# A change to a kernel

A Trainium2 kernel in raw Bass for eight cores. Each change is traced through the code before it is run; then its result is given, and at the end why.

## The inputs

From the reference program:

~~~python
D_MODEL = 1024
BATCH = 1
SEQ = 512
DEPTH = 1
GDN_HEADS = 4
GDN_DK = 64
GDN_DV = 64
GDN_CONV = 4
GDN_CHUNK = 64
MOBA_HEADS = 4
MOBA_HD = 64
MOBA_BLOCK = 256
MOBA_TOPK = 3
MOBA_QCHUNK = 32
MLA_HEADS = 4
MLA_Q_LORA = 192
MLA_KV_LORA = 128
MLA_NOPE = 64
MLA_ROPE = 32
MLA_V = 64
MLA_QBLOCK = 128
ROPE_THETA = 10000.0
S5_GROUP = 16
S5_GROUPS = 16
S5_WIDTH = S5_GROUP * S5_GROUPS
S5_STATE = 64
D_FF = 2816
FFN_CONV = 3
EPS = 1e-6
GDN_W = GDN_HEADS * GDN_DV
MOBA_W = MOBA_HEADS * MOBA_HD
MLA_W = MLA_HEADS * MLA_V
D_MIX = GDN_W + MOBA_W + MLA_W + S5_WIDTH
SPLITS = (GDN_HEADS * GDN_DK, GDN_HEADS * GDN_DK, GDN_W, GDN_W, GDN_HEADS, GDN_HEADS,
          MOBA_W, MOBA_W, MOBA_W,
          MLA_Q_LORA, MLA_KV_LORA, MLA_ROPE,
          S5_WIDTH)
N_IN = sum(SPLITS)
kernel_name = 'hymba_style_hybrid_trunk'
~~~

The reference program's inputs, by name, type and shape, before any split over the cores:

~~~text
x: float32 [1, 512, 1024]
norm1_g: float32 [1, 1024]
w_in: float32 [1, 1024, 2408]
gdn_conv_w: float32 [1, 4, 768]
gdn_a_log: float32 [1, 4]
gdn_dt_bias: float32 [1, 4]
gdn_norm_g: float32 [1, 64]
mla_q_norm_g: float32 [1, 192]
mla_w_uq: float32 [1, 192, 384]
mla_kv_norm_g: float32 [1, 128]
mla_w_ukv: float32 [1, 128, 512]
s5_lam_re: float32 [1, 16, 64]
s5_lam_im: float32 [1, 16, 64]
s5_b_re: float32 [1, 16, 64, 16]
s5_b_im: float32 [1, 16, 64, 16]
s5_c_re: float32 [1, 16, 16, 64]
s5_c_im: float32 [1, 16, 16, 64]
s5_d: float32 [1, 16, 16]
s5_log_dt: float32 [1, 16]
s5_glu_w: float32 [1, 256, 256]
s5_glu_b: float32 [1, 256]
w_out: float32 [1, 1024, 1024]
norm2_g: float32 [1, 1024]
ffn_w_up: float32 [1, 1024, 5632]
ffn_conv_w: float32 [1, 3, 5632]
ffn_w_down: float32 [1, 2816, 1024]
final_norm_g: float32 [1024]
~~~

## The kernel

This version passes the check below. Parts that the changes do not touch are left out, as marked.

~~~python
import math
from contextlib import ExitStack
import numpy as np
# ... lines 4 to 17 stand in the diff
HALO = 2
WIN = OWN + HALO
W0 = L - WIN
PAD = WIN
D = 1024
KD = D // P
H = 4
HD = 64
PAIRS = H // 2
CH = 64
NCH = L // CH
QC = 2
QT = QC * CH
# ... lines 31 to 35 left out
ST = G * NS // P
PROBS = 3
BLK = 4
DFF = 2816
JF = DFF // P
UPG = JF // 2
# ... lines 42 to 57 left out
CO, _at = {}, 0
for _n, _w in CONSTS:
    CO[_n] = _at
    _at += _w
CONST_COLS = _at
# ... lines 63 to 69 left out
UNIT = 4 * D
IN_UNITS = 6
U_TOK, U_LATE = 2, 5
U_OUT0 = IN_UNITS
U_UP0 = U_OUT0 + 2
# ... lines 75 to 83 stand in the diff
    def put(name, a):
        c[:a.shape[0], CO[name]:CO[name] + a.shape[1]] = a
    r = np.arange(P)
    j, i = r[:, None] % CH, np.arange(CH)[None, :]
    put("ident", np.eye(P, dtype=np.float32))
# ... lines 89 to 108 left out
    put("ropec", np.tile(np.concatenate([cos, cos]), (4, 1)))
# ... lines 110 to 141 left out
def weight_units(a):
    w_in, u = a["w_in"][0], np.zeros((UNITS, P, UNIT), np.float32)
    def cols(at, n, width=P):
# ... lines 145 to 148 left out
    for at, col, n in ((0, C_KR, 32), (32, C_KR + 16, 16), (48, C_KR, 16), (64, A_A, 4), (96, A_B, 4)):
# ... lines 150 to 170 left out
    up = a["ffn_w_up"][0].reshape(KD, P, 2, UPG, 256)
    u[U_UP0:U_UP0 + UPG] = up.transpose(3, 1, 0, 2, 4).reshape(UPG, P, UNIT)
    down = np.zeros((DPU * (UNITS - U_DOWN0), P, D), np.float32)
# ... lines 174 to 180 left out
def hybrid_core(nc, a):
    ctx = ExitStack()
    with ctx:
        def sb(name, shape, dt=F32):
            return ctx.enter_context(nc.sbuf_tensor(name, shape, dt))
        def sem(name):
            return ctx.enter_context(nc.semaphore(name))
        def sems(name):
            return [sem(f"{name}{p}") for p in range(PAIRS)]
        const = sb("const", [P, CONST_COLS])
# ... lines 191 to 193 left out
        rstd = sb("rstd", [P, L])
        fixed = sb("fixed", [P, 3])
        n1 = sb("n1", [P, KD])
        ones = sb("ones", [P, P])
        ident16 = sb("ident16", [WIN, WIN], BF16)
        mask16 = sb("mask16", [WIN, L], BF16)
        misc = sb("misc", [P, L])
# ... lines 201 to 208 stand in the diff
        GDN = 4 * 2 * L + 3 * L + 2 * 2 * QT
        expg = [sb(f"expg{p}", [P, QT]) for p in range(PAIRS)]
        glast = [sb(f"glast{p}", [P, NCH]) for p in range(PAIRS)]
        onorm = [sb(f"onorm{p}", [P, 2, QC]) for p in range(PAIRS)]
        mok = sb("mok", [P, PAIRS, L])
        moq = sb("moq", [P, PAIRS, WIN])
        mov = sb("mov", [P, BLK, 256])
        utok = sb("utok", [P, BLK, 256])
# ... lines 217 to 223 left out
        S5T = 2 * ST * P
        magz = sb("magz", [P, ST, WIN])
# ... lines 226 to 234 left out
        gate = sb("gate", [P, 2, WIN])
        q96 = sb("q96", [MLA_QK, H, WIN])
        probT = sb("probT", [P, 2, BLK, WIN])
# ... lines 238 to 255 stand in the diff
        for p in range(PAIRS):
            at, b, s = 0, {}, {}
            for n in ("KN", "LT", "KW", "KD"):
                b[n] = gdn[p][:, at:at + 2 * L].rearrange("p (c a i) -> p c a i", c=NCH, a=2)
                at += 2 * L
            for n in ("QD", "ATT"):
                b[n] = gdn[p][:, at:at + 2 * QT].rearrange("p (c a i) -> p c a i", c=QC, a=2)
                at += 2 * QT
            BLOCKED = at
            for n in ("DT", "M1", "U"):
                s[n] = gdn[p][:, at:at + L].rearrange("p (c i) -> p c i", c=NCH)
                at += L
# ... lines 268 to 274 stand in the diff
            stack_of.append(s)
        k0_raw = stack_of[0]["U"].rearrange("p c i -> p (c i)")
        rA, rB = (mov[0:4].rearrange("p b n -> p (b n)")[:, L * n:L * n + L] for n in range(2))
# ... lines 278 to 287 left out
        k96 = late[0:MLA_QK, 0:H * L].rearrange("p (h t) -> p h t", h=H)
        mlav = late[:, H * L:H * L + D].rearrange("p (b n) -> p b n", b=BLK)
# ... lines 290 to 302 stand in the diff
        both_parts = ps[:, 4 * L:8 * L].rearrange("p (h q c a i) -> p h q c a i", h=2, q=PAIRS, c=NCH // 2, a=2)
        beta_k = utok[:].rearrange("p b n -> p (b n)").rearrange("p (c a i) -> p c a i", c=NCH, a=2)
        YT = ps[0:CH, 2 * L:4 * L].rearrange("p (c n) -> p c n", c=NCH)
        WB = ps[:, 2 * L:4 * L]
# ... lines 307 to 313 stand in the diff
        tile_used = [sem(f"tile_used{b}") for b in range(2)]
        act_step, dve_step, pool_step = sem("scalar_step"), sem("vector_step"), sem("pool_step")
        cleared, identity_set, blocks_clear, pad_clear, masks16 = (sem(n) for n in (
            "constants_set", "identity_set", "blocks_cleared", "pad_cleared", "bf16_masks_ready"))
        s_n1, sq_ready, sq_added, gained, raw_used, rms_ps, rstd_ready, h_ready, k0_conv = (sem(n) for n in (
            "gain1_loaded", "squares", "squares_added", "frame_times_gain", "unnormed_used", "square_sums", "rstd_ready",
            "h_ready", "k0_convolved"))
        conv0, silu_done, row_act, row_dve = (sem(n) for n in (
            "conv_first_tap", "silu_done", "rows_by_scalar", "rows_by_vector"))
        qsq, q_ready = sem("q_squares"), sem("q_normed")
        pre_ps, pre_act, pre_dve, late_ps, late_act, late_dve = (sems(n) for n in (
# ... lines 325 to 331 left out
        V_NEW, O_SUMS, O_HALF, O_NORMED, MIXED = range(1, 6)
# ... lines 333 to 343 left out
        (cq_fac, kv_fac, cq_ready, kv_ready, q_copied, krot, kcopy) = (
            sem(n) for n in ("cq_factor", "ckv_factor", "cq_normed", "ckv_normed", "mla_q_copied", "rope_key",
                             "rope_key_copied"))
        sc_ps, sc_max, p_exp, diag_ready, pT_ps, pT_ready, pv_done, attmix = (sem(n) for n in (
            "scores", "scores_max", "prob_exp", "norm_diagonal", "prob_transposed", "probT_ready", "pv_done",
# ... lines 349 to 359 stand in the diff
            return vec[lo:hi, VO[name] + col:VO[name] + col + n]
        ident, istack = C("ident"), C("istack")
        S = lambda k: s5p[:, k, :]
        def blocks(t, c):
            return t[:, c].rearrange("p a i -> p (a i)")
        def flat(t):
            return t.rearrange("p c i -> p (c i)")
        def half(t, e):
            return t[HD * e:HD * e + HD]
        def ps3(b, n=NCH, at=0):
            return bank(b, n * CH, at).rearrange("p (c i) -> p c i", c=n)
        PARTS = {n: 8 for n in ("misc", "k0", "v0", "k1", "v1", "ckv", "mk0", "mk1", "mvA", "mvB", "uA", "uB")}
        PARTS.update(q=2, su=2, zm=4, cq=2)
# ... lines 373 to 382 left out
        slot_of = [u % RING if u < U_UP0 else FFN_SLOTS[(u - U_UP0) % len(FFN_SLOTS)] for u in range(UNITS)]
        turn = [slot_of[:u + 1].count(slot_of[u]) for u in range(UNITS)]
        def loaded(u):
# ... lines 386 to 398 stand in the diff
            out = []
            for name in plan:
                out += [(name.split()[0], int(name.split()[1]))] if " " in name else tile(name)
# ... lines 402 to 406 left out
        def woven(main, fill):
            out, n = [], 0
            for m, step in enumerate(main):
# ... lines 410 to 413 left out
                upto = round(len(fill) * share)
# ... lines 415 to 448 left out
        TN = {n: i for i, n in enumerate(TILES)}
        UNIT_FREE = {0: [done("k1")], 1: [done("ckv")], 2: [done("uB")], 3: [done("su")], 4: [done("zm")],
                     5: [done("mlavB"), (glu_ps, 2)]}
# ... lines 452 to 465 stand in the diff
        wide_free = {}
        last = None
# ... lines 468 to 483 left out
        def _(sp):
# ... lines 485 to 494 left out
            for u in range(1, UNITS):
                for s, n in slot_free(u):
                    sp.wait_ge(s, n)
                if u == U_UP0:
                    sp.wait_ge(krot, 1)
                    sp.dma_start(x2[:], a["window"]).then_inc(s_win, 16)
                pieces = slots[slot_of[u]]
                n = UNIT // len(pieces)
                for i, piece in enumerate(pieces):
                    m = n if u < UNITS - 1 else min(n, D * (JF - DPU * (UNITS - 1 - U_DOWN0)) - n * i)
# ... lines 505 to 515 stand in the diff
            def mm(out, lhsT, rhs, start=True, stop=True):
                return pe.matmul(out, lhsT, rhs, start=start, stop=stop)
            def weights_of(name):
                if name in ("misc", "k0", "v0"):
                    pe.wait_ge(first_loaded[SUB[name][1]], 16)
                elif name in SUB:
                    pe.wait_ge(*loaded(SUB[name][0]))
                elif name in ("mvA", "mvB", "uA", "uB"):
                    pe.wait_ge(*loaded(U_TOK))
            def project(name, i):
# ... lines 526 to 539 left out
                elif name in ("mvA", "mvB", "uA", "uB"):
                    m, k0 = 2 * (name[-1] == "B") + i // 4, 2 * (i % 4)
                    first, col = (P * m, 0) if name[0] == "m" else (P * m - PAD, 256)
# ... lines 543 to 611 left out
            for step, arg in ORDER:
# ... lines 613 to 824 left out
                elif step == "pv":
# ... lines 826 to 839 left out
                    ins.then_inc(pv_done, 1)
            for k in range(KD):
                if k % 4 == 0:
                    pe.wait_ge(x2_ready, k // 4 + 1)
# ... lines 844 to 895 stand in the diff
            def link(ins):
                chain_n[0] += 1
                ins.then_inc(act_step, 1)
                act.wait_ge(act_step, chain_n[0])
# ... lines 900 to 908 left out
            for step, arg in ORDER:
# ... lines 910 to 933 left out
                elif step == "evac":
# ... lines 935 to 939 left out
                        act.wait_ge(*done(name))
# ... lines 941 to 950 stand in the diff
                            act.activation(gq[:, p], bank(b, QT, QW * p + CONV), ACT.Copy,
                                           scale=V("conv", 6 * 3 + p)).then_inc(conv0, 1)
                    elif name == "qss":
                        act.wait_ge(*done(name))
                        link(act.activation(gqs[:].rearrange("p a t -> p (a t)"), bank(b, PAIRS * QT), ACT.Ln,
                                            bias=fixed[:, 0:1]))
                        act.activation(gqs[:].rearrange("p a t -> p (a t)"), gqs[:].rearrange("p a t -> p (a t)"), ACT.Exp,
                                       scale=-0.5, bias=fixed[:, 1:2]).then_inc(free, 1)
# ... lines 959 to 1002 left out
                    elif name in ("mlak0", "mlak1"):
                        for e in range(2):
                            ins = act.activation(k96[0:HD, 2 * int(name[-1]) + e], bank(b)[HD * e:HD * e + HD], ACT.Copy)
                        ins.then_inc(free, 1)
                    elif name in ("mlavA", "mlavB"):
                        m = 2 * (name == "mlavB")
                        act.activation(mlav[:, m:m + 2].rearrange("p m n -> p (m n)"), bank(b), ACT.Copy).then_inc(free, 1)
                elif step == "silu":
# ... lines 1011 to 1013 left out
                    if name == "k0":
# ... lines 1015 to 1021 stand in the diff
                        act.activation(gqs[:].rearrange("p a t -> p (a t)"), t, ACT.Square).then_inc(qsq, 1)
                elif step == "rows" and arg == 0:
                    act.wait_ge(*used("misc"))
                    act.activation(rA, misc[64:68, :], ACT.Identity, bias=V("dtb", lo=64, hi=68)).then_inc(row_act, 1)
                    act.activation(rC, misc[96:100, :], ACT.Tanh, scale=0.5).then_inc(row_act, 1)
# ... lines 1027 to 1031 left out
                    act.activation(rB, rB, ACT.Ln, bias=fixed[0:4, 2:3]).then_inc(row_act, 1)
                elif step == "rows":
                    act.wait_ge(row_dve, 2)
                    act.activation(rB, rows[0:4, :], ACT.Exp).then_inc(row_act, 1)
                    act.activation(rows[96:100, :], rD, ACT.Exp).then_inc(row_act, 1)
                elif step == "gnorm":
                    p = arg
                    t = flat(stack_of[p]["U"])
# ... lines 1040 to 1046 stand in the diff
                elif step == "gates":
                    p = arg
                    b, s = blocks_of[p], stack_of[p]
                    act.wait_ge(pre_ps[p], GAMMA)
                    act.activation(glast[p][:], ps3(6 + p)[:, :, CH - 1], ACT.Exp).then_inc(pre_act[p], 1)
# ... lines 1052 to 1058 stand in the diff
                    act.activation(flat(s["DT"]), flat(s["DT"]), ACT.Exp).then_inc(pre_act[p], 1)
                elif step in ("m1", "yt"):
# ... lines 1061 to 1064 left out
                elif step == "guw":
# ... lines 1066 to 1068 left out
                    act.activation(blocks_of[p]["W"].rearrange("p c a i -> p (c a i)"), WB, ACT.Copy,
                                   scale=-1.0).then_inc(late_act[p], 1)
# ... lines 1071 to 1099 left out
                elif step == "score":
# ... lines 1101 to 1107 left out
                    act.activation(prob[u % PROBS], bank(6 + u % 2)[0:WIN], ACT.Exp, bias=smx[:, 1, u:u + 1], scale=SCALE[m],
                                   accum_out=smx[:, 2, u:u + 1]).then_inc(p_exp, 1)
                elif step == "pt":
                    u = arg
                    if u >= 2:
                        act.wait_ge(pv_done, u - 1)
                    act.wait_ge(pT_ps, u + 1)
                    act.activation(probT[:, u % 2].rearrange("p k q -> p (k q)"), bank(0, BLK * WIN),
                                   ACT.Copy).then_inc(pT_ready, 1)
                elif step == "pv" and arg % 2:
# ... lines 1118 to 1185 stand in the diff
            def link(ins):
                chain_n[0] += 1
                ins.then_inc(dve_step, 1)
                dve.wait_ge(dve_step, chain_n[0])
            def taps(dst, b, at, col, name):
                for tap, back in ((2, 1), (1, 2), (0, 3)):
                    n = dst.shape[1]
                    skip = max(0, back - at)
                    src = k0_raw[:, 0:n - skip] if name == "k0" else bank(b, n - skip, at + skip - back)
                    ins = dve.scalar_tensor_tensor(dst[:, skip:], src,
                                                   V("conv", 6 * tap + col), dst[:, skip:], ALU.mult, ALU.add)
                    if back < 3:
                        link(ins)
                return ins
# ... lines 1200 to 1203 left out
            for step, arg in ORDER:
# ... lines 1205 to 1267 left out
                elif step == "evac":
                    name = arg
                    b, free = tile_bank(name), used(name)[0]
                    if name == "misc":
                        dve.wait_ge(*done(name))
                        dve.wait_ge(rstd_ready, 1)
                        dve.tensor_tensor(misc[:], bank(b), rstd[:], ALU.mult).then_inc(free, 1)
                    elif name == "k0":
                        dve.wait_ge(*done(name))
                        dve.tensor_tensor(k0_raw, bank(b), rstd[:], ALU.mult).then_inc(free, 1)
                        dve.wait_ge(*used(name))
# ... lines 1279 to 1290 stand in the diff
                        for p in range(PAIRS):
                            ins = taps(gq[:, p], b, QW * p + CONV, p, name)
                        ins.then_inc(free, 1)
                    elif name == "qss":
                        dve.wait_ge(*used(name))
                        dve.tensor_tensor(gq[:], gq[:], gqs[:], ALU.mult).then_inc(q_ready, 1)
# ... lines 1297 to 1302 left out
                        dve.tensor_tensor(r1, bank(b, WIN, 2 * WIN), C("ropec", WIN, off=W0), ALU.mult)
# ... lines 1304 to 1308 left out
                        dve.tensor_tensor(ropet[0:32, 0], misc[0:32], C("ropec", hi=32), ALU.mult)
                        link(dve.tensor_tensor(ropet[0:32, 1], misc[32:64], C("ropes", lo=32, hi=64), ALU.mult))
                        dve.tensor_tensor(k96[HD:MLA_QK, 0], ropet[0:32, 0], ropet[0:32, 1], ALU.add).then_inc(krot, 1)
                elif step == "rows" and arg == 0:
# ... lines 1313 to 1321 left out
                    dve.tensor_tensor(rD.rearrange("p (c i) -> p c i", c=NCH),
                                      gam[:, :, CH - 1:CH].broadcast_to([4, NCH, CH]), gam, ALU.subtract).then_inc(row_dve, 1)
                elif step == "rows":
                    dve.wait_ge(row_act, 5)
                    dve.tensor_tensor(rows[64:68, :], rC, rB, ALU.mult).then_inc(row_dve, 1)
                elif step == "gates":
# ... lines 1328 to 1334 stand in the diff
                    link(dve.tensor_tensor(s["DT"], ps3(6 + p), tokc(0, p), ALU.subtract))
                    dve.scalar_tensor_tensor(s["DT"], s["DT"], 0.0, C("dmask").unsqueeze(1).broadcast_to([P, NCH, CH]),
                                             ALU.min, ALU.add).then_inc(pre_dve[p], 1)
                    dve.wait_ge(pre_dve[p], K_NORMED)
                    dve.wait_ge(pre_ps[p], BETA)
# ... lines 1340 to 1346 stand in the diff
                    b, s = blocks_of[p], stack_of[p]
                    dve.wait_ge(pre_ps[p], KK)
                    dve.wait_ge(pre_act[p], DECAY)
# ... lines 1350 to 1353 left out
                    ins.then_inc(pre_dve[p], 1)
# ... lines 1355 to 1370 left out
                    dve.tensor_tensor(stack_of[p]["U"], ps3(4 + p), tokc(1, p), ALU.mult).then_inc(pre_dve[p], 1)
# ... lines 1372 to 1392 left out
                        dve.tensor_copy(s["state"][:, 1], kv).then_inc(state_ready[p], 1)
                    else:
                        dve.wait_ge(state_ready[p], c)
                        dve.scalar_tensor_tensor(s["state"][:, c + 1], s["state"][:, c], glast[p][:, c:c + 1], kv,
                                                 ALU.mult, ALU.add).then_inc(state_ready[p], 1)
# ... lines 1398 to 1476 left out
                elif step == "diag":
                    u = arg
                    dve.wait_ge(p_exp, u + 1)
                    if u >= PROBS:
                        dve.wait_ge(pT_ps, u - PROBS + 1)
# ... lines 1482 to 1546 stand in the diff
            def link(ins):
                chain_n[0] += 1
                ins.then_inc(pool_step, 1)
                pool.wait_ge(pool_step, chain_n[0])
# ... lines 1551 to 1553 left out
            pool.memset(fixed[:, 0:1], EPS).then_inc(cleared, 1)
# ... lines 1555 to 1567 left out
            for step, arg in ORDER:
                if step == "s5tab":
# ... lines 1570 to 1575 left out
                    for l in range(7):
                        n = 1 << l
                        lo, up = slice(P - n, P), slice(P - 2 * n, P - n)
# ... lines 1579 to 1609 left out
                elif step == "gv":
# ... lines 1611 to 1617 stand in the diff
                elif step == "horner":
# ... lines 1619 to 1640 left out
                elif step == "bu" and arg:
# ... lines 1642 to 1652 left out
                    pool.tensor_tensor(rot4[:, 1, :, 0], rot4[:, 1, :, 0], x0[:, 4], ALU.add).then_inc(rot_sum, 1)
                elif step == "scan":
                    pool.wait_ge(unrot, 1)
                    pool.tensor_tensor(prod[:, 0], prod[:, 0], prod[:, 1], ALU.add).then_inc(xs_ready, 1)
                    pool.tensor_tensor(prod[:, 2], prod[:, 2], prod[:, 3], ALU.subtract).then_inc(xs_ready, 1)
                elif step == "evac" and arg == "mlaq":
                    pool.wait_ge(xs_ready, 2)
                    pool.wait_ge(krot, 1)
# ... lines 1661 to 1670 stand in the diff
    from concourse.bass_utils import run_bass_kernel_spmd as _run
    a = {n: _np.asarray(inputs[n]) for n in _INS}
    nc = _bacc.Bacc("TRN2", target_bir_lowering=False, num_devices=1)
    shared = {"weights": weight_units(a), "vectors": vectors(a), "gain": _np.ascontiguousarray(a["final_norm_g"][None, :])}
    x = _np.concatenate([_np.zeros((L - OWN, D), _np.float32), a["x"][0]])
    maps = []
    for core in range(CORES):
# ... lines 1678 to 1685 left out
~~~

## The check

Each version is built for the chip and then run in the instruction-level simulator with its race detector on. The run must end, and the outputs must be finite and agree with the reference within bounds. A version can fail by a data race, a semaphore race, a deadlock, NaN or inf, wrong values, a read of memory that it has not written, or a refusal by the build. The simulator fills memory that was never written with NaN and refuses most reads of bytes that still belong to an earlier tile.

## Change 1, to the kernel above

~~~diff
--- before.py
+++ after.py
@@ -4,14 +4,13 @@
 import concourse.bass as bass
 from concourse import mybir
 F32 = mybir.dt.float32
-F32R = mybir.dt.float32r
 BF16 = mybir.dt.bfloat16
 ALU = mybir.AluOpType
 ACT = mybir.ActivationFunctionType
 AX = mybir.AxisListType
 CORES = 8
 RING = 3
-SPLIT = 5
+FFN_COLS = 66
 P = 128
 L = 512
 OWN = L // CORES
@@ -75,9 +74,7 @@
 U_DOWN0 = U_UP0 + UPG
 DPU = 4
 UNITS = U_DOWN0 + -(-JF // DPU)
-TAIL = 3
 WARM = 3
-QUANTA = DPU * UPG + JF
 WUQ, WUKV, WGLU = 2 * D, 3 * D, 3 * D + 512
 def constants(core):
     c = np.zeros((P, CONST_COLS), np.float32)
@@ -201,8 +198,8 @@
         rows = sb("rows", [P, L])
         tok = sb("tok", [P, NCH, 4, 2])
         aneg = sb("aneg", [P, 1])
-        gk = [sb(f"gk{p}", [P, L]) for p in range(PAIRS)]
-        gv = [sb(f"gv{p}", [P, L]) for p in range(PAIRS)]
+        gkv = sb("gkv", [P, 4, L])
+        gk, gv = ([gkv[:, 2 * j + p, :] for p in range(PAIRS)] for j in range(2))
         gq = sb("gq", [P, PAIRS, QT])
         gqs = sb("gqs", [P, PAIRS, QT])
         gz = sb("gz", [P, PAIRS, WIN])
@@ -238,18 +235,17 @@
         diag = sb("diag", [WIN, PROBS, WIN])
         smx = sb("smx", [WIN, 4, 2 * H])
         mix = sb("mix", [P, KD, WIN])
-        stat = sb("stat", [WIN, 5])
-        with ExitStack() as mixing:
-            gdn = [mixing.enter_context(nc.sbuf_tensor(f"gdn{p}", [P, GDN], F32)) for p in range(PAIRS)]
-            s5buf = mixing.enter_context(nc.sbuf_tensor("s5buf", [P, S5T + 4 * ST * WIN], F32))
-        w_hi = sb("w_hi", [P, SPLIT, D], F32R)
-        w_lo = sb("w_lo", [P, SPLIT, D], F32R)
-        h2_hi = sb("h2_hi", [P, KD, WIN], F32R)
-        h2_lo = sb("h2_lo", [P, KD, WIN], F32R)
-        g_parts = sb("g_parts", [P, JF, 2, OWN], F32R)
-        conv = [sb(f"conv{b}", [P, 4, OWN]) for b in range(2)]
-        upsb = [sb(f"upsb{b}", [WIN, L]) for b in range(2)]
-        g_sb = sb("g_sb", [P, 2, OWN])
+        stat = sb("stat", [P, 6])
+        arena = sb("arena", [P, PAIRS * GDN + S5T + 4 * ST * WIN])
+        gdn = [arena[:, GDN * p:GDN * p + GDN] for p in range(PAIRS)]
+        s5buf = arena[:, PAIRS * GDN:]
+        h2T = mok[:].rearrange("p a t -> p (a t)")[:, 0:KD * FFN_COLS].rearrange("p (k t) -> p k t", k=KD)
+        up_sb = [const[:, CO["ropec"] + 4 * WIN * b:CO["ropec"] + 4 * WIN * b + 4 * WIN].rearrange("p (m t) -> p m t", m=4)
+                 for b in range(2)]
+        conv = [magz[:].rearrange("p s t -> p (s t)")[:, 4 * OWN * b:4 * OWN * b + 4 * OWN].rearrange("p (m t) -> p m t", m=4)
+                for b in range(2)]
+        g_all = gkv[:].rearrange("p j t -> p (j t)")[:, 0:JF * OWN].rearrange("p (j t) -> p j t", j=JF)
+        rstd_row = gate[:, 0, :]
         def frame(k, first=0, n=L):
             return hT[:, k, PAD + first:PAD + first + n]
         blocks_of, stack_of = [], []
@@ -268,7 +264,7 @@
             b["Y"] = b["V"] = b["KN"]
             b["W"] = b["LT"]
             s["X"] = s["DT"]
-            s["state"] = gv[p][:].rearrange("p (c v) -> p c v", c=NCH)
+            s["state"] = gv[p].rearrange("p (c v) -> p c v", c=NCH)
             b["WT"] = gk[p][:, 0:2 * QT].rearrange("p (c a i) -> p c a i", c=QC, a=2)
             s["vnew"] = gk[p][:, 2 * QT:3 * QT].rearrange("p (c v) -> p c v", c=QC)
             blocks_of.append(b)
@@ -290,13 +286,14 @@
         prob = [late[0:WIN, H * L + D + L * b:H * L + D + L * b + L] for b in range(PROBS)]
         ropet = utok[:].rearrange("p b n -> p (b n)").rearrange("p (m t) -> p m t", m=2)
         x2 = utok[0:WIN].rearrange("p b n -> p (b n)")
-        x3 = mok[0:OWN].rearrange("p a t -> p (a t)")
-        junk = mov[0:WIN].rearrange("p b n -> p (b n)")
-        gain = [gv[hf][0:OWN, :] for hf in range(2)]
-        y_sb = [gk[hf][0:OWN, :] for hf in range(2)]
+        junk = mov[:].rearrange("p b n -> p (b n)")
+        gain = rstd
+        y_sb = gkv[:].rearrange("p j t -> p (j t)")[:, JF * OWN:JF * OWN + L]
         slots = [[ring[:, r, :]] for r in range(RING)] + [[late[:, 0:UNIT]], [rot[:], s5w[:, 0:2 * D]]]
-        S_FRAME, S_S5 = RING, RING + 1
-        FFN_SLOTS = [S_S5, U_LATE % RING, U_OUT0 % RING, S_FRAME, (U_OUT0 + 1) % RING]
+        slots += [[arena[:, UNIT * n:UNIT * n + UNIT]] for n in range(4)]
+        S_FRAME, S_S5, S_GDN, S_S5BUF = RING, RING + 1, RING + 2, RING + 5
+        FFN_SLOTS = [S_S5, S_S5BUF, U_LATE % RING, S_GDN, S_GDN + 1, S_GDN + 2, S_FRAME, U_OUT0 % RING,
+                     (U_OUT0 + 1) % RING]
         ps = ctx.enter_context(nc.psum_tensor("ps", [P, 8 * L], F32))
         def bank(b, n=L, at=0):
             return ps[:, b * L + at:b * L + at + n]
@@ -307,7 +304,7 @@
         s_x = [sem(f"frame_loaded{k}") for k in range(KD)]
         s_const, s_vec, s_win, s_gain, s_store = (sem(n) for n in (
             "constants_loaded", "vectors_loaded", "window_loaded", "gain_loaded", "stored"))
-        slot_loaded = [sem(f"weights_loaded{s}") for s in range(RING + 2)]
+        slot_loaded = [sem(f"weights_loaded{s}") for s in range(RING + 6)]
         first_loaded = [sem(f"first_tile_loaded{m}") for m in range(3)]
         tile_done = sem("tile_in_psum")
         side_done, side_used = ({n: sem(f"{n}_{what}") for n in ("qss", "tok")} for what in ("in_psum", "used"))
@@ -349,11 +346,10 @@
             "attention_mixed"))
         out_done, x2_ready, x2_sq, h2_t, h2_act, h2_dve = (sem(n) for n in (
             "out_product", "x2_ready", "x2_squares", "h2_transposed", "h2_by_scalar", "h2_by_vector"))
-        up_copied, up_t, up_tap, up_conv, up_silu, g_ready, first_half, x3_low, x3_ready, x3_sq, y_ready, up_mid, w_used = (
-            sem(n) for n in ("up_copied", "up_transposed", "up_first_tap", "up_conv_done", "up_silu", "g_ready", "first_half",
-                             "x3_low", "x3_ready", "x3_squares", "out_ready", "up_second_tap", "split_weights_used"))
-        hi_ready = [sem(f"high_parts{s}") for s in range(SPLIT)]
-        lo_ready = [sem(f"low_parts{s}") for s in range(SPLIT)]
+        up_done, up_scaled, up_tap, up_mid, up_conv, up_silu, g_ready, row_diag, row_ps, row_ready, down_done = (
+            sem(n) for n in ("up_in_psum", "up_scaled", "up_first_tap", "up_second_tap", "up_conv_done", "up_silu", "g_ready",
+                             "norm_diagonal2", "norm_row_ps", "norm_row_ready", "down_done"))
+        x3_sq, x3_sum, x3_fac, y_ready = (sem(n) for n in ("x3_squares", "x3_sums", "x3_factor", "out_ready"))
         def C(name, w=None, lo=0, hi=P, off=0):
             return const[lo:hi, CO[name] + off:CO[name] + off + (w or dict(CONSTS)[name])]
         def V(name, col=0, n=1, lo=0, hi=P):
@@ -386,13 +382,10 @@
             return slot_loaded[slot_of[u]], 16 * len(slots[slot_of[u]]) * turn[u]
         def slot(u):
             return slots[slot_of[u]][0]
-        def quantum(q):
-            u = U_UP0 + q // DPU
+        def weights_at(u, at, n):
             pieces = slots[slot_of[u]]
-            piece, at = divmod(q % DPU, DPU // len(pieces))
-            return u, pieces[piece][:, D * at:D * at + D]
-        def split(ready, q):
-            return ready[q % SPLIT], q // SPLIT + 1
+            piece, at = divmod(at, UNIT // len(pieces))
+            return pieces[piece][:, at:at + n]
         def tile(name):
             return [("proj", (name, i)) for i in range(PARTS.get(name, 1))] + [("evac", name)]
         def steps(plan):
@@ -452,14 +445,13 @@
         for n in range(2):
             UNIT_FREE[U_OUT0 + n] = [(out_done, max(i + 1 + (i == KD - 1) for i, k in enumerate(OUTS) if k // 4 == n))]
         for u in range(U_UP0, UNITS):
-            q = DPU * (u - U_UP0)
-            UNIT_FREE[u] = [split(lo_ready, n) for n in range(q, min(q + DPU, QUANTA))]
+            UNIT_FREE[u] = [(up_done, u - U_UP0 + 1)] if u < U_DOWN0 else [(down_done, u - U_DOWN0 + 1)]
         def slot_free(u):
             if turn[u] > 1:
                 return UNIT_FREE[max(v for v in range(u) if slot_of[v] == slot_of[u])]
-            return {S_FRAME: [(pv_done, 2 * H)], S_S5: [(y_ps, 1)]}.get(slot_of[u], [])
-        pool_lows = [q for q in range(QUANTA) if (q % 2 == 0 if q < DPU * UPG else q % 4 == 2)]
-        dve_lows = [q for q in range(QUANTA) if q not in pool_lows]
+            first = {S_FRAME: [(pv_done, 2 * H)], S_S5: [(y_ps, 1)], S_S5BUF: [(y_ps, 1)]}
+            first.update({S_GDN + n: [(late_dve[p], MIXED) for p in range(PAIRS)] for n in range(3)})
+            return first.get(slot_of[u], [])
         def head_of(u):
             return u // H, u % H
         SCALE = (HD ** -0.5, MLA_QK ** -0.5)
@@ -505,11 +497,13 @@
                     if m > 0:
                         sp.dma_start(piece[:, 0:m], a["weights"][u][:, n * i:n * i + m]).then_inc(loaded(u)[0], 16)
                 if u == U_UP0 + len(FFN_SLOTS):
+                    sp.wait_ge(kv_ready, 1)
                     for hf in range(2):
-                        sp.dma_start(gain[hf], a["gain"][:, L * hf:L * hf + L].broadcast_to([OWN, L])).then_inc(s_gain, 16)
+                        sp.dma_start(gain[OWN * hf:OWN * hf + OWN, :],
+                                     a["gain"][:, L * hf:L * hf + L].broadcast_to([OWN, L])).then_inc(s_gain, 16)
+            sp.wait_ge(y_ready, 1)
             for hf in range(2):
-                sp.wait_ge(y_ready, hf + 1)
-                sp.dma_start(a["out"][:, L * hf:L * hf + L], y_sb[hf]).then_inc(s_store, 16)
+                sp.dma_start(a["out"][:, L * hf:L * hf + L], y_sb[OWN * hf:OWN * hf + OWN, :]).then_inc(s_store, 16)
             sp.wait_ge(s_store, 32)
         @block.tensor
         def _(pe):
@@ -844,52 +838,39 @@
                 ins = pe.transpose(bank(2 + k // 4, WIN, WIN * (k % 4)), x2[:, P * k:P * k + P], ident[0:WIN, 0:WIN])
                 if k % 4 == 3:
                     ins.then_inc(h2_t, 1)
-            def transposed(g):
-                pe.wait_ge(up_copied, g + 1)
+            pe.wait_ge(h2_act, 1)
+            pe.wait_ge(h2_dve, 1)
+            for g in range(UPG):
+                u = U_UP0 + g
+                pe.wait_ge(*loaded(u))
+                if g == 1:
+                    pe.wait_ge(row_diag, 1)
+                    mm(bank(6, WIN), ones[0:WIN], diag[:, 0]).then_inc(row_ps, 1)
                 if g >= 2:
-                    pe.wait_ge(up_conv, 4 * (g - 1))
+                    pe.wait_ge(up_scaled, g - 1)
                 for m in range(4):
-                    ins = pe.transpose(bank(6 + g % 2, WIN, WIN * m), upsb[g % 2][:, P * m:P * m + P],
-                                       ident[0:WIN, 0:WIN])
-                ins.then_inc(up_t, 1)
-            for g in range(UPG):
-                out = bank(4 + g % 2)[0:WIN]
-                if g >= 2:
-                    pe.wait_ge(up_copied, g - 1)
-                for i in range(DPU):
-                    q = DPU * g + i
-                    pe.wait_ge(*split(lo_ready, q))
-                    for k in (2 * i, 2 * i + 1):
-                        if g == 0 and k % 4 == 0:
-                            pe.wait_ge(h2_act, k // 4 + 1)
-                        cols = slice(L * (k % 2), L * (k % 2) + L)
-                        mm(out, h2_hi[:, k], w_hi[:, q % SPLIT, cols], k == 0, False)
-                        mm(out, h2_hi[:, k], w_lo[:, q % SPLIT, cols], False, False)
-                        if g == 0 and k % 4 == 0:
-                            pe.wait_ge(h2_dve, k // 4 + 1)
-                        ins = mm(out, h2_lo[:, k], w_hi[:, q % SPLIT, cols], False, k == KD - 1)
-                    ins.then_inc(w_used, 1)
-                    if g and i == 1:
-                        transposed(g - 1)
+                    for k in range(KD):
+                        ins = mm(bank(4 + g % 2, FFN_COLS, FFN_COLS * m), weights_at(u, L * k + P * m, P), h2T[:, k],
+                                 k == 0, k == KD - 1)
+                ins.then_inc(up_done, 1)
+            def halves(lhsT, rhs, start, stop):
+                for hf in range(2):
+                    ins = mm(bank(0)[OWN * hf:OWN * hf + OWN], lhsT, rhs[hf], start, stop)
+                return ins
+            halves(C("ident", OWN, hi=WIN, off=HALO), [x2[:, L * hf:L * hf + L] for hf in range(2)], True, False)
+            for j in range(JF):
+                u = U_DOWN0 + j // DPU
+                if j % DPU == 0:
+                    pe.wait_ge(*loaded(u))
+                if j % 2 == 0:
+                    pe.wait_ge(g_ready, j // 2 + 1)
+                ins = halves(g_all[:, j], [weights_at(u, D * (j % DPU) + L * hf, L) for hf in range(2)], False, j == JF - 1)
+                if j % DPU == DPU - 1 or j == JF - 1:
+                    ins.then_inc(down_done, 1)
+            pe.wait_ge(x3_sq, 1)
             for hf in range(2):
-                mm(bank(hf), C("ident", P, hi=WIN, off=HALO), x2[:, L * hf:L * hf + L], True, False)
-            def down(j, hf):
-                s = (DPU * UPG + j) % SPLIT
-                for n, w in enumerate((w_hi, w_lo)):
-                    ins = mm(bank(hf), g_parts[:, j].rearrange("p a t -> p (a t)"), w[:, s, L * hf:L * hf + L],
-                             False, n == 1 and j == JF - 1)
-                return ins
-            for j in range(JF):
-                if j == 2:
-                    transposed(UPG - 1)
-                pe.wait_ge(*split(lo_ready, DPU * UPG + j))
-                pe.wait_ge(g_ready, j // 2 + 1)
-                ins = down(j, 0)
-                if j < JF - TAIL:
-                    down(j, 1).then_inc(w_used, 1)
-            ins.then_inc(first_half, 1)
-            for j in range(JF - TAIL, JF):
-                down(j, 1).then_inc(w_used, 1)
+                ins = mm(bank(1, 1)[OWN * hf:OWN * hf + OWN], istack, stat[:, 2:3])
+            ins.then_inc(x3_sum, 1)
         @block.scalar
         def _(act):
             chain_n = [0]
@@ -941,10 +922,10 @@
                     free = used(name)[0]
                     if name == "k0":
                         act.wait_ge(*used(name))
-                        act.activation(gk[0][:], k0_raw, ACT.Copy, scale=V("conv", 6 * 3 + 2)).then_inc(conv0, 1)
+                        act.activation(gk[0], k0_raw, ACT.Copy, scale=V("conv", 6 * 3 + 2)).then_inc(conv0, 1)
                     elif name in ("v0", "k1", "v1"):
                         p, j = int(name[1]), "qkv".index(name[0])
-                        act.activation((gk if j == 1 else gv)[p][:], bank(b), ACT.Copy,
+                        act.activation((gk if j == 1 else gv)[p], bank(b), ACT.Copy,
                                        scale=V("conv", 6 * 3 + 2 * j + p)).then_inc(conv0, 1)
                     elif name == "q":
                         for p in range(PAIRS):
@@ -1015,7 +996,7 @@
                         act.wait_ge(k0_conv, 1)
                     else:
                         act.wait_ge(*used(name))
-                    t = gq[:].rearrange("p a t -> p (a t)") if name == "q" else (gk if name[0] == "k" else gv)[int(name[1])][:]
+                    t = gq[:].rearrange("p a t -> p (a t)") if name == "q" else (gk if name[0] == "k" else gv)[int(name[1])]
                     act.activation(t, t, ACT.Silu).then_inc(silu_done, 1)
                     if name == "q":
                         act.wait_ge(silu_done, SILU.index("q") + 1)
@@ -1040,7 +1021,7 @@
                     if p:
                         use_ln_exp()
                     act.wait_ge(silu_done, SILU.index(f"k{p}") + 1)
-                    act.activation(t, gk[p][:], ACT.Square).then_inc(pre_act[p], 1)
+                    act.activation(t, gk[p], ACT.Square).then_inc(pre_act[p], 1)
                     act.wait_ge(pre_ps[p], K_SUMS)
                     link(act.activation(t, bank(4 + p), ACT.Ln, bias=fixed[:, 0:1]))
                     act.activation(t, t, ACT.Exp, scale=-0.5).then_inc(pre_act[p], 1)
@@ -1052,7 +1033,7 @@
                     act.activation(expg[p][:], bank(6 + p, QT, L - QT), ACT.Exp).then_inc(pre_act[p], 1)
                     act.wait_ge(pre_dve[p], K_NORMED)
                     act.wait_ge(blocks_clear, 2)
-                    kk = gk[p][:].rearrange("p (c i) -> p c i", c=NCH)
+                    kk = gk[p].rearrange("p (c i) -> p c i", c=NCH)
                     for e in range(2):
                         act.activation(half(b["KN"], e)[:, :, e, :], half(kk, e), ACT.Copy).then_inc(pre_act[p], 1)
                     act.wait_ge(pre_dve[p], DECAY_ARG)
@@ -1118,68 +1099,36 @@
                     pr = arg // 2
                     act.wait_ge(pv_done, arg + 1)
                     act.activation(mix[:, 2 + pr], bank(1, WIN), ACT.Copy).then_inc(attmix, 1)
-            def high(q):
-                u, raw = quantum(q)
-                act.wait_ge(*loaded(u))
-                if q >= SPLIT:
-                    act.wait_ge(w_used, q - SPLIT + 1)
-                act.activation(w_hi[:, q % SPLIT], raw, ACT.Copy).then_inc(split(hi_ready, q)[0], 1)
             for p in range(PAIRS):
                 act.wait_ge(late_dve[p], MIXED)
-            for q in range(SPLIT):
-                high(q)
-            for n in range(2):
-                act.wait_ge(h2_t, n + 1)
-                for k in range(4 * n, 4 * n + 4):
-                    ins = act.activation(h2_hi[:, k], bank(2 + n, WIN, WIN * (k % 4)), ACT.Copy, scale=V("n2", k))
-                ins.then_inc(h2_act, 1)
-            act.activation(junk, x2[:], ACT.Square, accum_out=stat[:, 0:1]).then_inc(x2_sq, 1)
+            act.wait_ge(h2_t, 1)
+            for k in range(4):
+                ins = act.activation(h2T[:, k, 0:WIN], bank(2, WIN, WIN * k), ACT.Copy, scale=V("n2", k))
+            ins.then_inc(h2_act, 1)
+            act.activation(junk[0:WIN], x2[:], ACT.Square, accum_out=stat[0:WIN, 0:1]).then_inc(x2_sq, 1)
             act.wait_ge(x2_sq, 1)
-            link(act.activation(stat[:, 1:2], stat[:, 0:1], ACT.Ln, scale=1.0 / D, bias=fixed[0:WIN, 0:1]))
-            link(act.activation(stat[:, 1:2], stat[:, 1:2], ACT.Exp, scale=-0.5))
+            link(act.activation(stat[0:WIN, 1:2], stat[0:WIN, 0:1], ACT.Ln, scale=1.0 / D, bias=fixed[0:WIN, 0:1]))
+            act.activation(stat[0:WIN, 1:2], stat[0:WIN, 1:2], ACT.Exp, scale=-0.5).then_inc(x2_sq, 1)
+            act.wait_ge(row_ps, 1)
+            act.activation(rstd_row, bank(6, WIN), ACT.Copy).then_inc(row_ready, 1)
             act.preload_act_table(ACT.Silu)
             def tile_of(g, m):
                 return m // 2 * JF + 2 * g + m % 2
-            def convolved(g):
-                act.wait_ge(up_t, g + 1)
+            for g in range(UPG):
+                act.wait_ge(up_scaled, g + 1)
                 if g >= 2:
                     act.wait_ge(g_ready, g - 1)
                 for m in range(4):
-                    act.activation(conv[g % 2][:, m], bank(6 + g % 2, OWN, WIN * m + HALO), ACT.Copy,
+                    act.activation(conv[g % 2][:, m], up_sb[g % 2][:, m, HALO:WIN], ACT.Copy,
                                    scale=V("taps", 2 * 2 * JF + tile_of(g, m))).then_inc(up_tap, 1)
-            def gated(g):
                 act.wait_ge(up_conv, 4 * g + 2)
                 act.activation(conv[g % 2][:, 0:2], conv[g % 2][:, 0:2], ACT.Silu).then_inc(up_silu, 1)
-            for g in range(UPG):
-                for q in (DPU * g + SPLIT, DPU * g + SPLIT + 1):
-                    high(q)
-                if g:
-                    convolved(g - 1)
-                high(DPU * g + SPLIT + 2)
-                act.wait_ge(w_used, DPU * g + DPU)
-                if g >= 2:
-                    act.wait_ge(up_t, g - 1)
-                act.activation(upsb[g % 2][:], bank(4 + g % 2)[0:WIN], ACT.Copy, scale=stat[:, 1:2]).then_inc(up_copied, 1)
-                if g:
-                    gated(g - 1)
-                high(DPU * g + SPLIT + 3)
-            for q in range(DPU * UPG + SPLIT, QUANTA):
-                high(q)
-                if q == DPU * UPG + SPLIT + 1:
-                    convolved(UPG - 1)
-                if q == DPU * UPG + SPLIT + 3:
-                    gated(UPG - 1)
             use_ln_exp()
-            for hf, (done_sem, n) in enumerate(((first_half, 1), (w_used, QUANTA))):
-                act.wait_ge(done_sem, n)
-                act.activation(x3[:, L * hf:L * hf + L], bank(hf)[OWN:P], ACT.Copy).then_inc(x3_low, 1)
-            for hf in range(2):
-                act.wait_ge(x3_ready, hf + 1)
-                act.activation(junk[0:OWN, L * hf:L * hf + L], x3[:, L * hf:L * hf + L], ACT.Square,
-                               accum_out=stat[0:OWN, 2 + 2 * hf:3 + 2 * hf]).then_inc(x3_sq, 1)
-            act.wait_ge(x3_ready, 3)
-            link(act.activation(stat[0:OWN, 3:4], stat[0:OWN, 2:3], ACT.Ln, scale=1.0 / D, bias=fixed[0:OWN, 0:1]))
-            act.activation(stat[0:OWN, 3:4], stat[0:OWN, 3:4], ACT.Exp, scale=-0.5).then_inc(x3_sq, 1)
+            act.wait_ge(down_done, UNITS - U_DOWN0)
+            act.activation(junk[:, 0:L], bank(0), ACT.Square, accum_out=stat[:, 2:3]).then_inc(x3_sq, 1)
+            act.wait_ge(x3_sum, 1)
+            link(act.activation(stat[:, 3:4], bank(1, 1), ACT.Ln, scale=1.0 / D, bias=fixed[:, 0:1]))
+            act.activation(stat[:, 3:4], stat[:, 3:4], ACT.Exp, scale=-0.5).then_inc(x3_fac, 1)
         @block.vector
         def _(dve):
             chain_n = [0]
@@ -1279,12 +1228,12 @@
                         dve.wait_ge(s_vec, 16)
                         conv_n += 1
                         dve.wait_ge(conv0, conv_n)
-                        taps(gk[0][:], b, 0, 2, name).then_inc(k0_conv, 1)
+                        taps(gk[0], b, 0, 2, name).then_inc(k0_conv, 1)
                     elif name in ("v0", "k1", "v1"):
                         p, j = int(name[1]), "qkv".index(name[0])
                         conv_n += 1
                         dve.wait_ge(conv0, conv_n)
-                        taps((gk if j == 1 else gv)[p][:], b, 0, 2 * j + p, name).then_inc(free, 1)
+                        taps((gk if j == 1 else gv)[p], b, 0, 2 * j + p, name).then_inc(free, 1)
                     elif name == "q":
                         conv_n += PAIRS
                         dve.wait_ge(conv0, conv_n)
@@ -1328,7 +1277,7 @@
                     p = arg
                     s = stack_of[p]
                     dve.wait_ge(pre_act[p], K_FACTOR)
-                    dve.tensor_tensor(gk[p][:], gk[p][:], flat(s["U"]), ALU.mult).then_inc(pre_dve[p], 1)
+                    dve.tensor_tensor(gk[p], gk[p], flat(s["U"]), ALU.mult).then_inc(pre_dve[p], 1)
                     dve.wait_ge(*used("tok"))
                     dve.wait_ge(pre_ps[p], GAMMA)
                     dve.wait_ge(pre_act[p], G_EXP)
@@ -1340,7 +1289,7 @@
                     if p == 0:
                         dve.wait_ge(row_act, 6)
                         dve.wait_ge(row_dve, 3)
-                    dve.tensor_tensor(beta_k[:, :, 0], gk[p][:].rearrange("p (c i) -> p c i", c=NCH), ps3(4 + p),
+                    dve.tensor_tensor(beta_k[:, :, 0], gk[p].rearrange("p (c i) -> p c i", c=NCH), ps3(4 + p),
                                       ALU.mult).then_inc(pre_dve[p], 1)
                 elif step == "gkk":
                     p = arg
@@ -1482,65 +1431,37 @@
                     link(dve.reciprocal(smx[:, 3, u:u + 1], smx[:, 2, u:u + 1]))
                     dve.tensor_scalar(diag[:, u % PROBS], C("ident", WIN, hi=WIN), smx[:, 3, u:u + 1], None,
                                       ALU.mult).then_inc(diag_ready, 1)
-            low_n = [0]
-            def lows(upto):
-                while low_n[0] < len(dve_lows) and dve_lows[low_n[0]] <= upto:
-                    q = dve_lows[low_n[0]]
-                    dve.wait_ge(*split(hi_ready, q))
-                    dve.tensor_tensor(w_lo[:, q % SPLIT], quantum(q)[1], w_hi[:, q % SPLIT].bitcast(F32),
-                                      ALU.subtract).then_inc(split(lo_ready, q)[0], 1)
-                    low_n[0] += 1
-            lows(SPLIT - 1)
             dve.wait_ge(s_win, 16)
             for hf in range(2):
                 dve.wait_ge(out_done, KD + hf)
                 dve.tensor_tensor(x2[:, L * hf:L * hf + L], x2[:, L * hf:L * hf + L], bank(2 + hf)[0:WIN],
                                   ALU.add).then_inc(x2_ready, 1)
-            for n in range(2):
-                dve.wait_ge(h2_act, n + 1)
-                for k in range(4 * n, 4 * n + 4):
-                    ins = dve.scalar_tensor_tensor(h2_lo[:, k], bank(2 + n, WIN, WIN * (k % 4)), V("n2", k),
-                                                   h2_hi[:, k].bitcast(F32), ALU.mult, ALU.subtract)
-                ins.then_inc(h2_dve, 1)
-            def convolved(g):
+            dve.wait_ge(h2_t, 2)
+            for k in range(4, KD):
+                ins = dve.tensor_scalar(h2T[:, k, 0:WIN], bank(3, WIN, WIN * (k % 4)), V("n2", k), None, ALU.mult)
+            ins.then_inc(h2_dve, 1)
+            dve.wait_ge(x2_sq, 2)
+            dve.tensor_scalar(diag[:, 0], C("ident", WIN, hi=WIN), stat[0:WIN, 1:2], None, ALU.mult).then_inc(row_diag, 1)
+            dve.wait_ge(row_ready, 1)
+            for g in range(UPG):
+                dve.wait_ge(up_done, g + 1)
+                up = bank(4 + g % 2, 4 * FFN_COLS).rearrange("p (m t) -> p m t", m=4)[:, :, 0:WIN]
+                dve.tensor_tensor(up_sb[g % 2], up, rstd_row.unsqueeze(1).broadcast_to([P, 4, WIN]),
+                                  ALU.mult).then_inc(up_scaled, 1)
                 for tap, tap_sem, out_sem in ((1, up_tap, up_mid), (0, up_mid, up_conv)):
                     for m in range(4):
                         dve.wait_ge(tap_sem, 4 * g + (4 if tap else m + 1))
                         t = conv[g % 2][:, m]
-                        dve.scalar_tensor_tensor(t, bank(6 + g % 2, OWN, WIN * m + tap),
+                        dve.scalar_tensor_tensor(t, up_sb[g % 2][:, m, tap:tap + OWN],
                                                  V("taps", 2 * JF * tap + m // 2 * JF + 2 * g + m % 2), t, ALU.mult,
                                                  ALU.add).then_inc(out_sem, 1)
-            def gated(g):
                 dve.wait_ge(up_conv, 4 * g + 4)
                 dve.wait_ge(up_silu, g + 1)
-                link(dve.tensor_tensor(g_sb[:], conv[g % 2][:, 0:2], conv[g % 2][:, 2:4], ALU.mult))
-                parts = g_parts[:, 2 * g:2 * g + 2]
-                link(dve.tensor_copy(parts[:, :, 0], g_sb[:]))
-                dve.tensor_tensor(parts[:, :, 1], g_sb[:], parts[:, :, 0].bitcast(F32), ALU.subtract).then_inc(g_ready, 1)
-                dve.wait_ge(g_ready, g + 1)
-            for g in range(UPG):
-                lows(DPU * g + SPLIT)
-                if g:
-                    convolved(g - 1)
-                lows(DPU * g + SPLIT + 2)
-                if g:
-                    gated(g - 1)
-            lows(DPU * UPG + SPLIT + 1)
-            convolved(UPG - 1)
-            lows(DPU * UPG + SPLIT + 3)
-            gated(UPG - 1)
-            lows(QUANTA - 1)
-            for hf in range(2):
-                dve.wait_ge(x3_low, hf + 1)
-                dve.tensor_tensor(x3[:, L * hf:L * hf + L], x3[:, L * hf:L * hf + L], bank(hf)[0:OWN],
-                                  ALU.add).then_inc(x3_ready, 1)
-            dve.wait_ge(x3_sq, 2)
-            dve.tensor_tensor(stat[0:OWN, 2:3], stat[0:OWN, 2:3], stat[0:OWN, 4:5], ALU.add).then_inc(x3_ready, 1)
+                dve.tensor_tensor(g_all[:, 2 * g:2 * g + 2], conv[g % 2][:, 0:2], conv[g % 2][:, 2:4],
+                                  ALU.mult).then_inc(g_ready, 1)
             dve.wait_ge(s_gain, 32)
-            dve.wait_ge(x3_sq, 3)
-            for hf in range(2):
-                dve.scalar_tensor_tensor(y_sb[hf], x3[:, L * hf:L * hf + L], stat[0:OWN, 3:4],
-                                         gain[hf], ALU.mult, ALU.mult).then_inc(y_ready, 1)
+            dve.wait_ge(x3_fac, 1)
+            dve.scalar_tensor_tensor(y_sb, bank(0), stat[:, 3:4], gain[:], ALU.mult, ALU.mult).then_inc(y_ready, 1)
         @block.gpsimd
         def _(pool):
             chain_n = [0]
@@ -1611,7 +1532,7 @@
                     p = arg
                     pool.wait_ge(pre_ps[p], KQ)
                     pool.wait_ge(silu_done, SILU.index(f"v{p}") + 1)
-                    vv = gv[p][:].rearrange("p (c i) -> p c i", c=NCH)
+                    vv = gv[p].rearrange("p (c i) -> p c i", c=NCH)
                     for e in range(2):
                         copy(half(blocks_of[p]["V"], e)[:, :, e, :], half(vv, e)).then_inc(vbd_ready[p], 1)
                         pool.wait_ge(vbd_ready[p], e + 1)
@@ -1661,10 +1582,6 @@
                     for h in range(1, H):
                         copy(k96[HD:MLA_QK, h], k96[HD:MLA_QK, 0]).then_inc(kcopy, 1)
                         pool.wait_ge(kcopy, h)
-            for q in pool_lows:
-                pool.wait_ge(*split(hi_ready, q))
-                pool.tensor_tensor(w_lo[:, q % SPLIT], quantum(q)[1], w_hi[:, q % SPLIT].bitcast(F32),
-                                   ALU.subtract).then_inc(split(lo_ready, q)[0], 1)
 def kernel(**inputs):
     import numpy as _np
     import concourse.bacc as _bacc
~~~

### Trace

1. The diff, hunk by hunk.
 - Constants: `F32R`, `SPLIT`, `TAIL`, `QUANTA` go and `FFN_COLS = 66` arrives.
 - SBUF: `gkv` [P,4,512] replaces `gk`/`gv`. `stat` is [P,6]. `arena` holds `gdn` and `s5buf`. `h2T` lies on `mok`, `up_sb` on `const`, `conv` on `magz`, `g_all` and `y_sb` on `gkv`, `rstd_row` on `gate`, `gain` on `rstd`, `junk` on `mov`.
 - Slots: four arena slots are added, `slot_loaded` has RING+6 entries, and `FFN_SLOTS` has nine.
 - Semaphores: `up_done`, `up_scaled`, `row_*`, `down_done`, `x3_*` replace the split ones.
 - `weights_at` replaces `quantum`. `UNIT_FREE` and `slot_free` are rewritten.
 - SP: gain loads wait on `kv_ready`, and the stores come after one `y_ready`.
 - PE: up products in banks 4/5, a row broadcast in bank 6, down products in bank 0, sums in bank 1.
 - ACT, DVE: new FFN sequences. Pool: the low-part loop is gone. Several `gk[p][:]` become `gk[p]`.

2. Sizes. `GDN` = 4·1024 + 3·512 + 512 = 6144. With ST = 8, `S5T` = 2048 and 4·8·66 = 2112, so `s5buf` has 4160 columns and `arena` 16448. Slots 0 to 2 of the arena cover 0:12288, exactly both `gdn` blocks. Slot 3 covers 12288:16384, inside `s5buf`. `h2T` needs 528 of 1024. `conv` needs 512 of magz's 528. `g_all` needs 22·64 = 1408 and `y_sb` ends at 1920 of 2048. All fit.

3. Does `up_sb` leave `ropec`? Two buffers of 264 columns make 528 from `CO["ropec"]`, while the table is 512 wide, so 16 columns fall into the next constant. The `CONSTS` order is in lines left out, so which one is hit cannot be read. The later users are `ident` and `istack`. Open, without a finding.

4. Arena slots. `S_GDN + n` waits `late_dve[p] >= MIXED` for both pairs, which is needed because slot 1 straddles both blocks (6144 is inside 4096:8192). `S_S5BUF` waits `y_ps >= 1`, as `S_S5` does. The S5 readers' exact lines are left out.

5. The unit ring. `FFN_SLOTS` has nine slots, so unit U_UP0+9 is the first to reuse one: it needs `UNIT_FREE[U_UP0]` = `(up_done, 1)`. The PE increments `up_done` once per g, 11 in all. For down units, `down_done` rises at j = 3, 7, 11, 15, 19 and 21, six times, equal to UNITS − U_DOWN0 = 6. Counts agree.

6. `weights_at`. For the two-piece slot, UNIT // 2 = 2048. Up reads start at 512k + 128m, length 128; down reads start at 1024i + 512hf, length 512. Neither crosses 2048. The last unit has 2 rows of D = 2048 columns loaded, and j = 20, 21 read just those.

7. Start of the FFN, PE side. The loop waits `x2_ready >= 1` at k = 0 and `x2_ready >= 2` at k = 4. After k = 3 it gives `h2_t` = 1, after k = 7 `h2_t` = 2. DVE writes `x2[:, 0:512]` and gives `x2_ready` 1, then waits `out_done >= KD + 1`, writes `x2[:, 512:1024]` and gives 2.

8. ACT side. It waits `late_dve[p] >= MIXED`, then `act.wait_ge(h2_t, 1)`, copies k = 0..3 from bank 2, then runs `act.activation(junk[0:WIN], x2[:], ACT.Square, accum_out=stat[0:WIN, 0:1])`. The operand is all 1024 columns. What orders the second half? `h2_t` = 1 is incremented by the k = 3 transpose, before the PE waits for `x2_ready` 2. So it covers only `x2_ready` 1, that is columns 0:512.

9. Could another ACT wait cover columns 512:1024? `late_dve` MIXED is the GDN output, which feeds `mix` and the output product, so it precedes both additions. The ACT lines between that wait and the Square are all printed, and none names `x2_ready` or `h2_t` 2. The removed code waited `h2_t >= n + 1` for n = 0 and 1 before the same Square, and that second wait carried the order. Now it belongs to DVE only (`dve.wait_ge(h2_t, 2)`). DVE's write of `x2[:, 512:1024]` and ACT's read of it are on two engines with no semaphore chain between them. The Trainium skill's overview page states that engines run in parallel and synchronize only through semaphores. By timing the four ACT copies may often let the DVE add finish, but nothing enforces it. This is a read-after-write data race.

10. Row factor. ACT's Ln and Exp are linked. Exp gives `x2_sq` 2, DVE waits for it and writes `diag[:, 0]`, PE at g = 1 waits `row_diag` and fills bank 6, ACT copies it to `rstd_row`, and DVE waits `row_ready` before g = 0's scaling. PE needs only `up_scaled` g − 1 from g = 2, so no cycle forms.

11. Up loop. At g = 0 PE fills bank 4, DVE scales into `up_sb[0]`, ACT writes `conv[0]` taps, and DVE waits `up_tap >= 4` before the tap 1 work. At g = 5, `up_tap >= 24` and `up_mid >= 21..24`. At g = 10, PE waits `up_scaled >= 9`, so bank 4 from g = 8 has been read. `up_sb` is rewritten at g + 2 after DVE has waited for all four ACT reads of g. `conv` is rewritten after `g_ready >= g - 1`. These close.

12. Down product. Two groups share bank 0 on partitions 0:64 and 64:128. Their `start` clears hit different quadrants, and the Trainium skill's PSUM page says groups in different quadrants of a bank are independent. `g_ready >= j // 2 + 1` reaches 11 at j = 20. ACT waits `down_done >= 6`, squares bank 0, PE waits `x3_sq` and writes bank 1, ACT waits `x3_sum`, and DVE waits `x3_fac` before it reads bank 0. No two engines meet there.

13. Operands: `scalar_tensor_tensor` takes one PSUM tensor (`bank(0)`), an SBUF scalar and SBUF `gain`. Scaling takes PSUM and SBUF. The matmuls are fp32 with a 512 or smaller free dimension. Nothing here is refused.

14. Weighing. The only fault the printed lines establish is the one of steps 8 and 9: ACT's Square over the whole of `x2` after `h2_t >= 1`, unordered with DVE's second-half add. It is missing order on every schedule, so a race detector should report it. The overflow of `up_sb` remains a lesser unknown. The forecast is a data race on `x2[:, 512:1024]`.

Verdict before the run: it fails with a data race (chance of passing: 7 in 100).

### Result

The version failed with a data race.

~~~text
RaceCondition: Single-core race (core 0)
READ(utok) without proper synchronization with prior op WRITE(utok) which is DVE instruction #243, but this READ is only synchronized with DVE instructions through #242.
Prior Instruction I-2539 : DVE TensorTensor wait:S[out_product]>=9 out=[dt.float32@utok_set+512:[[1024, 66], [1, 512]]] in=[dt.float32@utok_set+512:[[1024, 66], [1, 512]], dt.float32@ps_set+1536:[[4096, 66], [1, 512]]] op=AluOpType.add  update:S[x2_ready]++1
Current Instruction I-1964 : ACT Activation out=[dt.float32@mov_set:[[1024, 66], [1, 1024]], dt.float32@stat_set:[[6, 66], [1, 1]]] in=[dt.float32@utok_set:[[1024, 66], [1, 1024]], 0, 1, 0] func=ActivationFunctionType.Square  update:S[x2_squares]++1
~~~

## Trying a fix

Steps 8 and 9 found this fault. The READ of `utok_set` is ACT's Square over all 1024 columns of `x2`; the WRITE is DVE #243, I-2539, the add at +512 that gives `x2_ready` 2. `h2_t >= 1` reaches only #242. ACT needs the second count itself, immediately before the Square.

~~~diff
--- before.py
+++ after.py
@@ -1106,4 +1106,5 @@
                 ins = act.activation(h2T[:, k, 0:WIN], bank(2, WIN, WIN * k), ACT.Copy, scale=V("n2", k))
             ins.then_inc(h2_act, 1)
+            act.wait_ge(x2_ready, 2)
             act.activation(junk[0:WIN], x2[:], ACT.Square, accum_out=stat[0:WIN, 0:1]).then_inc(x2_sq, 1)
             act.wait_ge(x2_sq, 1)
~~~

`x2_ready` reaches 2 only when both DVE adds have completed, so the Square is ordered after each half. DVE gives that count without waiting for the Square or for `h2_act`, so no cycle forms, and no other count moves. What remains is a second fault behind this one: the 16 columns of `up_sb` past `ropec`, or a left-out reader of the arena slots or of `mok`, `magz` and `gate`. Passing is likely. Chance of passing: 84 in 100.

The patched version passed the check.

The run confirms that one added wait closes the race and that the check reports no further fault; the patched version was not run on a chip. The patch cures the fault and keeps the whole change. ACT gives up only starting the Square before the second add, which correctness forbids. "ACT needs the second count itself" is too strict: `act.wait_ge(h2_t, 2)` there would also order it, through PE's wait for `x2_ready` 2.

## Why change 1 failed

The rule comes from the skill's overview page: engines run in parallel and synchronize only through semaphores. Before the change, the loop `act.wait_ge(h2_t, n + 1)` ran for n = 0 and 1 ahead of the Square, so its second pass protected the second half of `x2`. A chip could therefore square that half before its addition and get a wrong norm factor (not run).

The trace in hindsight. Steps 7 to 9 decided it, with the right pair, columns and lost wait.

Step 5 is false in "so unit U_UP0+9 is the first to reuse one": `U_LATE % RING` is 5 % 3 = 2, a ring slot already used by units 2 and 5. Unit U_UP0+2 takes it, so its `turn` exceeds 1 and it waits on `UNIT_FREE[5]`, `done("mlavB")` and `(glu_ps, 2)`. U_UP0+9 is the first to reuse a slot filled by an FFN unit.

Step 3's 16 columns past the 512 of `ropec` stand in the patched version too, so the check accepts them. Step 4 rested on left-out S5 readers; the patched version keeps those waits.

To carry over. When a change splits work between two engines and one of them loses a wait, check every later read of the shared data on that engine against the counts it still waits for, here `h2_t` 1 against the two halves of `x2`.
